# A change to a kernel

A Trainium2 kernel in Tile. Each change is traced through the code before it is run; then its result is given, and at the end why.

## The inputs

From the reference program:

~~~python
D_MODEL = 1024
BATCH = 1
SEQ = 1024
DEPTH = 1
D_RNN = D_MODEL
RNN_BLOCKS = 8
RNN_BLOCK_W = D_RNN // RNN_BLOCKS
CONV_RNN = 4
RG_LRU_C = 8.0
DIFF_HEADS = 4
DIFF_HEAD_DIM = 64
DIFF_QK = DIFF_HEADS * 2 * DIFF_HEAD_DIM
DIFF_WIDTH = DIFF_HEADS * 2 * DIFF_HEAD_DIM
FOX_HEADS = 8
FOX_HEAD_DIM = 64
FOX_WIDTH = FOX_HEADS * FOX_HEAD_DIM
N_BUCKETS = 32
MAX_EXACT = N_BUCKETS // 2
MAX_DISTANCE = 128
Q_BLOCK = 128
D_FF = ((8 * D_MODEL // 3 + 127) // 128) * 128
CONV_FFN = 3
N_BRANCH = 3
EPS = 1e-6
IN_WIDTHS = (D_RNN, D_RNN, DIFF_QK, DIFF_QK, DIFF_WIDTH, FOX_WIDTH, FOX_WIDTH, FOX_WIDTH, FOX_HEADS, N_BRANCH * D_MODEL)
N_IN = int(sum(IN_WIDTHS))
IN_SPLITS = tuple(int(v) for v in np.cumsum(IN_WIDTHS)[:-1])
MIX_WIDTH = 2 * D_MODEL
SSD_WIDTH = MIX_WIDTH // 2
SSD_HEAD_DIM = 64
SSD_HEADS = SSD_WIDTH // SSD_HEAD_DIM
SSD_GROUPS = 2
SSD_HEADS_PER_GROUP = SSD_HEADS // SSD_GROUPS
SSD_STATE = 128
SSD_CONV = 4
SSD_CHUNK = 128
HGRN_WIDTH = MIX_WIDTH // 4
def setup_inputs(seed=0):
    out = dict(first_inputs(seed))
    for name, value in second_inputs(seed + 1).items():
        if name != "x":
            out[name + "_2"] = value
    return out
def setup_inputs(seed=0):
    import zlib
    import numpy as np
    out = dict(_drawn_inputs(seed))
    spreads = {}
    factors = {'rg_b_r': 64.0,
     'rg_b_i': 55.795,
     'diff_lq1': 8.0,
     'diff_subln_g': 4.408,
     'gate_b': 8.0,
     'norm2_g': 4.648,
     'ffn_conv_b': 4.464,
     'ssd_d_2': 2.671}
    for name, (base, spread) in spreads.items():
        noise = np.random.default_rng([zlib.crc32(name.encode()), seed]).standard_normal(out[name].shape)
        drawn = base * np.exp(spread * noise) if base else spread * noise
        out[name] = __import__('jax').numpy.asarray(drawn.astype(out[name].dtype))
    for name, factor in factors.items():
        out[name] = (out[name] * factor).astype(out[name].dtype)
    return out
~~~

## The kernel

This version passes the check below. Parts that the changes do not touch are left out, as marked.

~~~python
import math
from contextlib import ExitStack, contextmanager
from itertools import chain, islice
import numpy as np
import concourse.bass as bass
import concourse.tile as tile
from concourse import mybir
F32 = mybir.dt.float32
F32R = mybir.dt.float32r
I32 = mybir.dt.int32
AF = mybir.ActivationFunctionType
ALU = mybir.AluOpType
AX = mybir.AxisListType
PSUM = bass.MemoryType.PSUM
DRAM = bass.MemoryType.DRAM
P = 128
T = 1024
NT = 8
D = 1024
# ... lines 20 to 31 left out
        return math.trunc(v / q) * q
    a = cut(math.pi / 2, 11)
    b = cut(math.pi / 2 - a, 11)
    return a, b, math.pi / 2 - a - b
def constants():
    i = np.arange(P)
    oh = np.zeros((32, T), np.float32)
    for n in range(T):
        oh[bucket(T - 1 - n), n] = 1.0
    mk = np.zeros((7, P, P), np.int32)
    for lv in range(7):
        b = 64 >> lv
        mk[lv] = (i[:, None] // (2 * b) == i[None, :] // (2 * b)) & (i[:, None] % (2 * b) < b) & (i[None, :] % (2 * b) >= b)
    eye = np.eye(P, dtype=np.float32)
    return {
        "ident": eye,
        "onehot": oh,
        "flip": np.ascontiguousarray(eye[::-1]),
        "cmask": np.where(i[:, None] >= i[None, :], 0.0, 1e30).astype(np.float32),
        "hmask": mk,
        "triu": np.where(i[:, None] <= i[None, :], 0.0, -3e38).astype(np.float32),
    }
class K:
    def __init__(s, tc, I, C, ctx):
        s.tc, s.nc, s.I, s.C, s.ctx = tc, tc.nc, I, C, ctx
        pool = lambda name, bufs, **k: ctx.enter_context(tc.tile_pool(name=name, bufs=bufs, **k))
        s.cst = pool("cst", 1)
        s.small = pool("small", 4)
# ... lines 60 to 84 stand in the diff
        for c in main:
            owed += c * ratio
            while owed > 0:
                got = next(fill, None)
                if got is None:
                    break
                owed -= got
        for _ in fill:
            pass
    def consts(s):
        nc = s.nc
        s.ident = s.cst.tile([P, P], F32, name="ident")
        s.mh = s.cst.tile([P, 1], F32, name="mh")
        nc.gpsimd.memset(s.mh, -0.5)
        s.one = s.cst.tile([P, 1], F32, name="one")
        nc.gpsimd.memset(s.one, 1.0)
    VEC = [
        ("rnn_conv_w", 32), ("rnn_conv_b", 8), ("rg_b_r", 8), ("rg_b_i", 8), ("rg_a", 8),
        ("gate_b", 24), ("diff_subln_g", 1),
        ("ffn_conv_w", 132), ("ffn_conv_b", 44),
        ("ssd_conv_w_2", 48), ("ssd_conv_b_2", 12), ("ssd_norm_w_2", 8), ("hgrn_norm_w_2", 4),
        ("s5_norm_w_2", 4), ("hgrn_lower_bounds_2", 4), ("s5_glu_b_2", 8), ("s5_d_2", 4),
    ]
    def vectors(s, vp):
        nc = s.nc
        rows = sum(r for _, r in s.VEC)
        nb = (rows + P - 1) // P
        s.cv = s.cst.tile([P, nb * P], F32, name="cv")
        s.col = {}
        raw = vp.tile([P, nb, P], F32, name="vraw")
        nc.gpsimd.memset(raw, 0.0)
        at = 0
# ... lines 117 to 128 left out
        for b in range(nb):
            t = s.tt()
# ... lines 131 to 135 left out
    def wload(s, src, shape):
        raw = s.wp.tile(shape, F32, name=s.nm("wr"), tag="wr", bufs=s.NW[0])
        s.nc.sync.dma_start(out=raw, in_=src)
        hi = s.wp.tile(shape, F32R, name=s.nm("wh"), tag="wh", bufs=s.NW[1])
        lo = s.wp.tile(shape, F32R, name=s.nm("wl"), tag="wl", bufs=s.NW[2])
        return s.split(raw, hi, lo, s.weng)
    NW = (3, 4, 4)
    def wc(s, src, c0, n=P):
        return s.wload(src[:, :, c0 : c0 + n], [P, src.shape[1], n])
# ... lines 145 to 159 left out
        ps = ps[:, half * 512 : half * 512 + 512]
# ... lines 161 to 165 left out
    def proj_c(s, ps, w, H, m=P):
# ... lines 167 to 178 left out
    def proj_cy(s, ps, w, H, m=P):
# ... lines 180 to 184 left out
                s.mm(ps[:m, f], a, h[:, k, :], k == 0, False)
                s.mm(ps[:m, f], a, l[:, k, :], False, False)
                s.mm(ps[:m, f], b, h[:, k, :], False, k == nk - 1)
            if k % 2:
                yield 2.6
    def proj_t(s, ps, w, H, t):
        h, l = (H[0], H[2]) if t < 4 else (H[1], H[3])
        c = (t % 4) * P
        for i, (k, whi, wlo) in enumerate(w):
            st, sp = i == 0, i == len(w) - 1
            a, b = h[:, k, c : c + P], l[:, k, c : c + P]
            s.mm(ps, a, whi, st, False)
            s.mm(ps, a, wlo, False, False)
            s.mm(ps, b, whi, False, sp)
    def slot(s, b=False, shape=(P, 8, 512)):
        return (s.hb if b else s.hp).tile(list(shape), F32R, name=s.nm("H"), tag="H")
    def newH(s):
        return [s.slot() for _ in range(4)]
    def rstd(s, ss, n, cols=1):
        nc = s.nc
        v = s.small.tile([P, cols], F32, name=s.nm("var"), tag=f"var{cols}")
        r = s.small.tile([P, cols], F32, name=s.nm("rstd"), tag=f"rstd{cols}")
        nc.gpsimd.tensor_scalar(out=v, in0=ss, scalar1=1.0 / n, scalar2=EPS, op0=ALU.mult, op1=ALU.add)
        for c in range(cols):
            nc.gpsimd.tensor_tensor(out=r[:, c : c + 1], in0=v[:, c : c + 1], in1=s.mh, op=ALU.pow)
        return r
    def to_H(s, xn, H, t, new=None):
# ... lines 212 to 218 stand in the diff
            for k in range(n):
                nc.tensor.transpose(ps[:, k * P : (k + 1) * P], xn[:, (k0 + k) * P : (k0 + k + 1) * P], s.ident)
            ps = ps.rearrange("p (k c) -> p k c", c=P)
            o = hi[:, k0 : k0 + n, c : c + P]
            nc.scalar.activation(o, ps, AF.Copy)
            nc.vector.tensor_tensor(out=lo[:, k0 : k0 + n, c : c + P], in0=ps, in1=o.bitcast(F32), op=ALU.subtract)
    def bcast(s, pool, src, n, name, bufs=1):
        t = pool.tile([P, n], F32, name=s.nm(name), tag=name, bufs=bufs)
        s.nc.sync.dma_start(out=t, in_=src.partition_broadcast(P))
        return t
    def norm(s, xt, G, pool, tag="xn", bufs=2):
        nc = s.nc
        xn = pool.tile([P, D], F32, name=s.nm("xn"), tag=tag, bufs=bufs)
        ss = s.sm("ssq")
        nc.scalar.activation(xn, xt, AF.Square, accum_out=ss)
        r = s.rstd(ss, D)
        nc.vector.scalar_tensor_tensor(out=xn, in0=xt, scalar=r, in1=G, op0=ALU.mult, op1=ALU.mult)
        return xn
    def stage_h1(s, p, bias):
        nc = s.nc
        w_in = s.I["w_in"][0].rearrange("(k p) c -> p k c", p=P)
        H = s.newH()
        G = None
        s.pre = []
        for t in range(NT):
            xt = p.tile([P, D], F32, name=s.nm("x"), tag="x", bufs=4)
            nc.sync.dma_start(out=xt, in_=s.I["x"][0, t * P : (t + 1) * P, :])
            if t == 0:
# ... lines 247 to 256 stand in the diff
            s.proj_h(ps, w, H, 1)
        return H
    def gates(s, p, H, out):
        nc = s.nc
        w_in = s.I["w_in"][0].rearrange("(k p) c -> p k c", p=P)
        gb = s.cst.tile([P, 24], F32, name="gbh")
        nc.vector.tensor_scalar(out=gb, in0=s.cv[:, s.col["gate_b"] : s.col["gate_b"] + 24], scalar1=0.5, scalar2=None, op0=ALU.mult)
        for j in range(24):
            w = s.wc(w_in, 5128 + j * P)
            ps = s.pp()
            yield from s.proj_cy(ps, w, H)
            g = p.tile([P, T], F32, name=s.nm("g"), tag="g", bufs=2)
            nc.scalar.activation(g, ps, AF.Tanh, bias=gb[:, j : j + 1], scale=0.5)
            nc.sync.dma_start(out=out[j], in_=g)
            yield 0.0
    def rnn(s, p, H, out, gates):
        nc = s.nc
        w_in = s.I["w_in"][0].rearrange("(k p) c -> p k c", p=P)
        v = lambda n: p.tile([P, 8], F32, name=n, bufs=1)
        av = s.cv[:, s.col["rg_a"] : s.col["rg_a"] + 8]
        sp = s.softplus(av, -1.0, lambda: p.tile([P, 8], F32, name=s.nm("sp"), tag=s.nm("sp")))
        nsp8, sp8 = v("nsp8"), v("sp8")
        nc.vector.tensor_scalar(out=sp8, in0=sp, scalar1=8.0, scalar2=None, op0=ALU.mult)
        nc.vector.tensor_scalar(out=nsp8, in0=sp, scalar1=-8.0, scalar2=None, op0=ALU.mult)
        gw = []
        for n in ("rg_w_r", "rg_w_i"):
            raw = p.tile([P, 8, P], F32, name=n + "raw", tag="a2", bufs=1)
            nc.sync.dma_start(out=raw, in_=s.I[n][0].rearrange("n c d -> c n d"))
            gw.append(s.split(raw, p.tile([P, 8, P], F32R, name=n + "h", bufs=1), p.tile([P, 8, P], F32R, name=n + "l", bufs=1)))
        big = lambda n, b, dt=F32: p.tile([P, T], dt, name=s.nm(n), tag=n, bufs=b)
        def conv(j):
            if j < 2:
                ps = s.pre[j][0]
            else:
                ps = s.pp()
                s.proj_c(ps, s.wc(w_in, j * P), H)
# ... lines 293 to 299 left out
        def ri(j, x):
            res = []
            for (wh, wl), bias in zip(gw, ("rg_b_r", "rg_b_i")):
                ps = s.pp()
# ... lines 304 to 325 left out
        def gate(j, r, h):
            ps = s.pp()
            s.proj_c(ps, s.wc(w_in, 1024 + j * P), H)
# ... lines 329 to 332 left out
        for g in range(5):
# ... lines 334 to 339 left out
            if g == 0:
                for _ in islice(gates, 5):
                    pass
# ... lines 343 to 371 left out
    def lam_and_bias(s, p, TBd):
# ... lines 373 to 379 left out
        for hf in range(2):
            t = s.tt()
# ... lines 382 to 388 left out
        for h in range(4):
# ... lines 390 to 393 left out
            for hf in range(2):
                t = s.tt()
# ... lines 396 to 411 left out
    def qk(s, p, w, H, scale, tag, res):
        nc = s.nc
        ps = s.pp()
# ... lines 415 to 418 left out
        for c, (r, o) in enumerate((halves, halves[::-1])):
            if l is not None:
                nc.scalar.activation(h[o, c, :], ps[r], AF.Copy, scale=scale)
            nc.scalar.activation(h[r, c, :], ps[r], AF.Copy, scale=scale)
            nc.vector.scalar_tensor_tensor(out=h[o, c, :] if l is None else l[r], in0=ps[r], scalar=scale, in1=h[r, c, :].bitcast(F32), op0=ALU.mult, op1=ALU.subtract)
        res.append((h, l))
    def att_proj(s, p, H, u, R):
        w_in = s.I["w_in"][0].rearrange("(k p) c -> p k c", p=P)
        base, i = (2048, u) if u < 4 else (3584, u - 4)
        res = []
        yield from s.qk(p, s.wc(w_in, base + i * P), H, -0.125, "q", res)
        yield from s.qk(p, s.wc(w_in, base + 512 + i * P), H, 1.0, "k", res)
        q, k = res
        if u % 2 == 0:
            s.V = [p.tile([P, NT, P], F32, name=s.nm("v"), tag="v", bufs=3) for _ in range(2)]
            w = s.wt(w_in, base + 1024 + i * P)
            for t in range(0, NT, 2):
                ps = s.pp()
# ... lines 437 to 452 left out
    def transpose_row(s, pt, w, nk):
        nc = s.nc
        for b0 in range(0, nk // P, 4):
            nb = min(4, nk // P - b0)
            t = s.tt()
            for b in range(nb):
                nc.tensor.transpose(t[:, b * P : b * P + P], w[:, (b0 + b) * P : (b0 + b + 1) * P], s.ident)
            t3 = t.rearrange("p (b c) -> p b c", c=P)
            if b0 == 0:
                nc.scalar.activation(pt[:, b0 : b0 + nb, :], t3[:, :nb, :], AF.Copy)
            else:
                nc.vector.tensor_copy(pt[:, b0 : b0 + nb, :], t3[:, :nb, :])
    def sm(s, n):
        return s.small.tile([P, 1], F32, name=s.nm(n), tag=n)
    def diff_steps(s, p, R, u, tb, nlam, g8, out):
        nc = s.nc
        q, k, v = R[u]
        def first(i, res):
            nk = (i + 1) * P
            E, S = [], []
            for c in range(2):
                ps = s.ss()
# ... lines 475 to 488 left out
        def second(i, e, r0, res):
# ... lines 490 to 492 left out
            o = s.tt()
            for b in range(i + 1):
                nc.tensor.matmul(out=o[:, :P], lhsT=pt[:, b, :], rhs=v[:, b, :], start=b == 0, stop=b == i)
            ob = p.tile([P, P], F32, name=s.nm("ob"), tag="ob", bufs=2)
            ssq = s.sm("ssqo")
            nc.scalar.activation(ob, o[:, :P], AF.Square, scale=r0, accum_out=ssq)
            rs = s.rstd(ssq, P)
            nc.vector.tensor_scalar(out=ob, in0=o[:, :P], scalar1=r0, scalar2=rs, op0=ALU.mult, op1=ALU.mult)
            res += [i, ob]
            yield 0.22 * (i + 1)
        def third(i, ob):
            t = s.tt()
            nc.tensor.transpose(t[:, :P], ob, s.ident)
# ... lines 506 to 525 left out
    def fox_forget(s, p, gp, H, out):
        nc = s.nc
        w_in = s.I["w_in"][0].rearrange("(k p) c -> p k c", p=P)
        ps = s.pp()
        s.proj_c(ps, s.wc(w_in, 5120, 8), H, 8)
# ... lines 531 to 536 left out
        rows = d.rearrange("h (c t) -> (h c) t", t=P)
        nc.sync.dma_start(out=d, in_=z)
        parts = wide()[:64].rearrange("p (n t) -> p n t", t=P)
        at = iter(range(NT))
        take = lambda: parts[:, next(at), :]
        x = take()
        nc.sync.dma_start(out=x, in_=rows)
# ... lines 544 to 550 left out
    def fox_steps(s, p, R, u, mask, csum, out):
# ... lines 552 to 554 left out
        for a in range(2):
            nb = p.tile([P, T], F32, name=s.nm("nb"), tag="nb", bufs=2)
            nc.sync.dma_start(out=nb, in_=csum[(u - 4) * 2 + a].partition_broadcast(P))
            nc.vector.tensor_scalar(out=nb, in0=nb, scalar1=-1.0, scalar2=None, op0=ALU.mult)
            NB.append(nb)
        def first(i, out):
            nk = (i + 1) * P
            res = []
            for a in range(2):
                ps = s.ss()
# ... lines 565 to 577 left out
            out += [i, res]
        def second(i, res, out):
            ob = p.tile([P, P], F32, name=s.nm("ob"), tag="ob", bufs=2)
            pts = []
            for e, _ in res:
                pt = p.tile([P, NT, P], F32, name=s.nm("pt"), tag="pt", bufs=2)
                s.transpose_row(pt, e, (i + 1) * P)
                pts.append(pt)
                yield 0.11 * (i + 1)
            o = s.tt()
            for a, (pt, (_, r0)) in enumerate(zip(pts, res)):
                oa = o[:, a * 64 : a * 64 + 64]
                for b in range(i + 1):
                    nc.tensor.matmul(out=oa, lhsT=pt[:, b, :], rhs=v[:, b, a * 64 : a * 64 + 64], start=b == 0, stop=b == i)
                nc.vector.tensor_scalar(out=ob[:, a * 64 : a * 64 + 64], in0=oa, scalar1=r0, scalar2=None, op0=ALU.mult)
                yield 0.22 * (i + 1)
            out += [i, ob]
        def third(i, ob):
            t = s.tt()
            nc.tensor.transpose(t[:, :P], ob, s.ident)
            yT = p.tile([P, P], F32, name=s.nm("yT"), tag="yT", bufs=2)
            nc.scalar.activation(yT, t[:, :P], AF.Copy)
            nc.sync.dma_start(out=out[:, i * P : i * P + P], in_=yT)
        yield from s.stages(first, second, third)
    def stage_branches(s, YR, YD, YF, G, MR, TBd):
        nc = s.nc
        GATES = (4, 3, 4, 2, 4, 3, 3, 0)
        with ExitStack() as x:
# ... lines 606 to 612 stand in the diff
                    s.vectors(vp)
                    for _ in bias:
                        pass
                gates = s.gates(gp, H, G)
# ... lines 617 to 623 stand in the diff
                g8 = c1.tile([P, 1], F32, name="g8")
                nc.vector.tensor_scalar(out=g8, in0=s.vec("diff_subln_g"), scalar1=1.0 - (0.8 - 0.6 * math.exp(0.0)), scalar2=None, op0=ALU.mult)
                p = x.enter_context(s.tc.tile_pool(name="att", bufs=1))
                s.pend = [None, None]
                R = {}
                for _ in s.att_proj(p, H, 0, R):
                    pass
                for u in range(8):
                    if u < 4:
                        tb = p.tile([P, T], F32, name=s.nm("tb"), tag="nb", bufs=2)
                        nc.sync.dma_start(out=tb, in_=TBd[u])
                        main = s.diff_steps(p, R, u, tb, s.nlam, g8, YD[u])
                    else:
                        main = s.fox_steps(p, R, u, mask, csum, YF[u - 4])
                    if u == 7:
                        main = chain(main, s.behind(), s.behind())
                    def fill():
                        if u == 1:
                            yield s.fox_forget(p, gp, H, csum)
                        if u < 7:
                            yield from s.att_proj(p, H, u + 1, R)
                        yield from islice(gates, 5 * GATES[u])
                        if u == 7:
                            yield from s.merge_rnn(gp, G, YR, YD, MR)
                    n = 10.4 * (GATES[u] + (2 if u < 7 else 8) + (2 if u in (1, 3, 5) else 0) + (1 if u == 1 else 0))
                    s.weave(main, fill(), n / (24.0 if u < 4 else 36.0))
    def merge_rnn(s, p, G, YR, YD, MR):
# ... lines 651 to 659 left out
        for d in range(NT):
            w = s.wc(src, d * P)
            g = big()
            nc.sync.dma_start(out=g, in_=G[d])
            ps = s.pp()
# ... lines 665 to 668 left out
    def load_Y(s, p, Y, bufs):
        y4 = [s.slot(False, (P, 2, 4, 512)) for _ in range(2)]
# ... lines 671 to 677 left out
    def merge(s, p, m, G, MR, Yt, YF, M):
        nc = s.nc
        nk = 4
        for b, wn in enumerate(("w_br_diff", "w_br_fox"), 1):
# ... lines 682 to 686 left out
            for d in range(NT):
                w = s.wc(src, d * P)
                g = p.tile([P, T], F32, name=s.nm("gl"), tag="g", bufs=3)
                nc.sync.dma_start(out=g, in_=G[b * 8 + d])
                if b == 1:
                    nc.sync.dma_start(out=m[:, d, :], in_=MR[d])
                ps = s.pp()
# ... lines 694 to 702 left out
    def wout(s, p, M, x2, H):
# ... lines 704 to 708 left out
        for c in range(2):
            w = s.wt(src, c * 256)
            for t in range(0, NT, 4):
                ps = s.pp().rearrange("p (t c) -> p t c", c=256)
# ... lines 713 to 718 left out
        xn = None
        late = []
        for t in range(NT):
            if t < NT:
                ps = s.pp()
# ... lines 724 to 726 left out
            if t:
                if t % 4 == 1:
                    H[t // 4], H[2 + t // 4] = (s.slot() for _ in range(2))
                if t < NT - 1:
                    s.to_H(xn, H, t - 1)
            if t < NT - 2:
                xn = s.norm(x2[:, t, :], G2, p, "g", 3)
            else:
                late.append(s.norm(x2[:, t, :], G2, s.wp, "wr", s.NW[0]))
            yield 6.1
        s.defer(H, late)
    def defer(s, H, late):
        def rest(new):
            for t, xn in enumerate(late, NT - len(late)):
                s.to_H(xn, H, t, new)
        s.rest = rest
    def stage_ffn(s, H, x2, x3, H3out=True):
# ... lines 744 to 747 left out
        with ExitStack() as x:
            p = x.enter_context(s.tc.tile_pool(name="ff", bufs=2))
# ... lines 750 to 752 left out
            def ups(g):
                act = s.slot(True, (P, 2, 2, T))
                for j in range(2):
                    f = 2 * g + j
                    U = []
                    ws = [(off, s.pp(), s.wc(up, (off + f) * P)) for off in (0, NF)] if f == 0 else []
                    for half in range(2):
                        for _, ps, w in ws:
                            s.proj_h(ps, w, H, half)
                        if ws and not half:
                            s.rest(s.ss)
                    for q, off in enumerate((0, NF)):
                        if ws:
                            ps = ws[q][1]
                        else:
                            ps = s.pp()
                            s.proj_c(ps, s.wc(up, (off + f) * P), H)
# ... lines 770 to 780 left out
            def downs(gs, acts):
# ... lines 782 to 785 left out
                rows, late = [], []
                for t in range(NT):
                    ps = s.ss()
# ... lines 789 to 799 left out
                    if last:
                        if t % 4 == 2:
                            H3[t // 4], H3[2 + t // 4] = (s.slot() for _ in range(2))
                        if t > 1:
                            s.to_H(rows[t - 2], H3, t - 2)
                        xf = s.norm(x2[:, t, :], Gf, p, "u", 4)
                        nc.sync.dma_start(out=x3[t], in_=xf)
                        if t < NT - 2:
                            rows.append(s.norm(xf, Gp, p, "u", 4))
                        else:
                            late.append(s.norm(xf, Gp, s.wp, "wr", s.NW[0]))
# ... lines 811 to 832 left out
    def ts(s, out, a, s1, op0, s2=None, op1=None):
        if op1 is None:
# ... lines 835 to 921 left out
    def s5_prep(s, p):
        nc = s.nc
        I = s.I
        new = lambda n, sh, tag=None: p.tile([P] + sh, F32, name="p_" + n, tag="p_" + (tag or n))
# ... lines 926 to 928 left out
        lr, li = new("lr", [16]), new("li", [16])
        for i, o in enumerate((lr, li)):
            t = s.pp()
# ... lines 932 to 934 left out
        step = new("step", [16])
# ... lines 936 to 938 left out
        br, bi = new("br", [16, 16], "W0"), new("bi", [16, 16], "W1")
        for o, n in ((br, "s5_b_re_2"), (bi, "s5_b_im_2")):
            nc.sync.dma_start(out=o, in_=I[n][0].rearrange("(q g) p h -> (g p) q h", g=2))
        cr, nci = new("cr", [16, 16]), new("nci", [16, 16])
        craw = new("craw", [4, 2, 64], "st")
        for o, n, sign in ((cr, "s5_c_re_2", 1.0), (nci, "s5_c_im_2", -1.0)):
# ... lines 945 to 947 left out
            t = s.pp()
# ... lines 949 to 955 left out
        mag, ang = new("mag", [16]), new("ang", [16])
# ... lines 957 to 961 left out
        PR, PI_ = new("PR", [16, 9]), new("PI", [16, 9])
        tm = new("tm", [16, 9])
# ... lines 964 to 974 left out
        f1, f2 = new("f1", [16]), new("f2", [16])
        for i in range(9):
            a, b = (new(n, [16], t) for n, t in zip((f"ph{i}", f"pi{i}"), (("nr", "den"), ("t1", "cor"), (None, None))[min(i, 2)]))
# ... lines 978 to 985 left out
        TB = [[new(f"T{k}{j}", [16, n]) for j in range(2)] for k, n in enumerate((16, 8))]
# ... lines 987 to 994 left out
        nr, den, cor, coi, t1 = (new(n, [16]) for n in ("nr", "den", "cor", "coi", "t1"))
# ... lines 996 to 1010 left out
        bbr, bbi = new("bbr", [16, 16]), new("bbi", [16, 16])
        tb = new("tb", [16, 16], "tw")
        bq = lambda X: X.unsqueeze(2).to_broadcast([P, 16, 16])
        s.cmul(bbr, bbi, bq(cor), bq(coi), br, bi, tb)
        zero = new("zero", [7 * 16], "tw")
# ... lines 1016 to 1019 left out
        def products(part):
# ... lines 1021 to 1027 left out
            CA = [p.tile([P, 2, 9, 16], F32, name=s.nm("p_CA"), tag=f"p_CA{j}") for j in range(2)]
# ... lines 1029 to 1038 left out
        W, CA = products(0)
        yield 0.3
        for part in range(8):
# ... lines 1042 to 1045 left out
            t = s.pp()
# ... lines 1047 to 1052 left out
            t = s.pp()
# ... lines 1054 to 1059 left out
            TC = [p.tile([P, 2, 8, 16], F32, name=s.nm("p_TC"), tag=f"p_W{j}") for j in range(2)]
# ... lines 1061 to 1070 left out
            if part < 7:
                W, CA = products(part + 1)
            yield 0.3
            yield 0.3
    def s5_core(s, p, H, YH, YL):
        nc = s.nc
        w_in = s.I["w_in_2"][0].rearrange("(k p) c -> p k c", p=P)
# ... lines 1078 to 1080 left out
        def front(i):
            ps = s.pp()
            w = s.wc(w_in, 4624 + i * P)
# ... lines 1084 to 1098 left out
        def core(i, UT):
            G, CA, TC = four("G", [2, 4, P], "GK", 2), four("CA", [2, 4, P], "CA"), four("TC", [2, 4, P], "TC")
            for o, d in ((G, s.s5G), (CA, s.s5CA), (TC, s.s5T)):
                nc.sync.dma_start(out=o, in_=d[i])
            xx = [s.tt(), s.tt()]
            for q in range(4):
                for g2 in range(2):
                    r = slice(g2 * 64, g2 * 64 + 64)
                    for j in range(2):
                        nc.tensor.matmul(out=xx[j][r, q * P : q * P + P], lhsT=G[:, j, q, r], rhs=UT[:, 2 * q + g2, :], start=True, stop=True)
# ... lines 1109 to 1131 left out
        def back(i, UT, KI, CA, S):
            ysb = four("ysb", [8, P], "a", 3)
            for g2 in range(2):
                t = s.tt()
# ... lines 1136 to 1167 left out
    def s5_gate(s, H, gate):
        w_in = s.I["w_in_2"][0].rearrange("(k p) c -> p k c", p=P)
        for c in range(2):
            w = s.wt(w_in, 5136 + c * 256)
            for t in range(0, NT, 2):
                ps = s.tt().rearrange("p (t c) -> p t c", c=256)
# ... lines 1174 to 1177 left out
    def s5_glu(s, p, gate, YH, YL, MIX):
        nc = s.nc
        I = s.I
# ... lines 1181 to 1184 left out
        for t in range(NT):
            ps = s.pp()
# ... lines 1187 to 1198 left out
            ss = s.sm("ssq")
            nc.scalar.activation(v[:, 512:], v[:, :512], AF.Square, accum_out=ss)
            r = s.rstd(ss, 512)
            nc.vector.scalar_tensor_tensor(out=v[:, :512], in0=v[:, :512], scalar=r, in1=W5, op0=ALU.mult, op1=ALU.mult)
            nc.sync.dma_start(out=MIX[t][:, 1536:2048], in_=v[:, :512])
    def stage_hgrn(s, H, MIX):
        nc = s.nc
        I = s.I
        w_in = I["w_in_2"][0].rearrange("(k p) c -> p k c", p=P)
        with ExitStack() as x:
            c1 = x.enter_context(s.tc.tile_pool(name="hgc", bufs=1))
            p = x.enter_context(s.tc.tile_pool(name="hg", bufs=1))
# ... lines 1211 to 1225 left out
            def front(hd):
                ps = s.pp()
                s.proj_c(ps, s.wc(w_in, 2576 + hd * P), H)
# ... lines 1229 to 1231 left out
                ps = s.pp()
                s.proj_c(ps, s.wc(w_in, 3088 + hd * P), H)
# ... lines 1234 to 1242 left out
            def values(hp):
                out = []
                for c0, func in ((3600, AF.Copy), (4112, AF.Silu)):
                    w = s.wt(w_in, c0 + hp * 256)
                    dst = p.tile([P, NT, 256], F32, name=s.nm("vg"), tag=f"vg{c0}", bufs=s.nvg)
                    for t in range(NT):
                        ps = s.pp()
# ... lines 1250 to 1255 left out
            def levels(hd):
# ... lines 1257 to 1259 left out
                for c in range(0, NT, 4):
                    t = s.tt()
# ... lines 1262 to 1266 left out
                for lv in range(7):
# ... lines 1268 to 1277 left out
                    for c in range(0, NT, 4):
                        t = s.tt()
# ... lines 1280 to 1284 left out
            def across(hd):
                q, k, cum, A = QK.pop(hd)
# ... lines 1287 to 1297 left out
                for c in range(0, NT, 4):
                    t = s.tt()
# ... lines 1300 to 1303 left out
                ob = p.tile([P, NT, P], F32, name=s.nm("ob"), tag="ob")
                S = None
                for c in range(NT):
                    vc = V[:, c, :]
                    o = s.tt()
# ... lines 1309 to 1311 left out
                    if c < NT - 1:
                        st = s.tt()
# ... lines 1314 to 1320 left out
                    ss = s.sm("ssq")
                    nc.scalar.activation(ob[:, c, :], o[:, :P], AF.Square, accum_out=ss)
                    r = s.rstd(ss, P)
                    nc.vector.scalar_tensor_tensor(out=ob[:, c, :], in0=o[:, :P], scalar=r, in1=GS[:, c, :], op0=ALU.mult, op1=ALU.mult)
                    yield 0.8
                nc.sync.dma_start(out=MIX[:, :, 1024 + hd * P : 1024 + hd * P + P].rearrange("t p d -> p t d"), in_=ob)
            s.nvg = 1
            for _ in front(0):
                pass
            z = s.ssd_z(p, H, s.z_d)
            for _ in islice(z, 6):
                pass
            s.weave(levels(0), values(0), 42.0 / 16)
            s.weave(across(0), front(1), 21.0 / 7)
            s.weave(levels(1), chain(front(2), s.ssd_dt(p, H, s.CL, s.CD, s.ac_d)), 31.0 / 16)
            s.weave(across(1), islice(z, 6), 15.0 / 7)
            s.weave(levels(2), values(1), 42.0 / 16)
            s.weave(across(2), front(3), 21.0 / 7)
            s.weave(levels(3), islice(z, 8), 21.0 / 16)
            s.weave(across(3), z, 12.0 / 7)
    def ssd_z(s, p, H, z_d):
        w_in = s.I["w_in_2"][0].rearrange("(k p) c -> p k c", p=P)
        for c in range(4):
            w = s.wt(w_in, c * 256)
            for t in range(NT):
                ps = s.pp()
# ... lines 1347 to 1349 left out
                s.nc.sync.dma_start(out=z_d[t][:, c * 256 : c * 256 + 256], in_=zt)
                yield 2.6
    def ssd_xbc(s, p, H, xs_d, bc_d, bt_d):
        nc = s.nc
        w_in = s.I["w_in_2"][0].rearrange("(k p) c -> p k c", p=P)
        for j in range(12):
            ps = s.pp()
            w = s.wc(w_in, 1024 + j * P)
# ... lines 1358 to 1370 left out
            if j >= 8:
                nc.sync.dma_start(out=bc_d[:, :, j - 8, :].rearrange("c p t -> p c t"), in_=xc.rearrange("p (c t) -> p c t", t=P))
            if j < 10:
                xt = p.tile([P, NT, P], F32, name=s.nm("sxt"), tag="sxt", bufs=2)
                for c in range(0, NT, 4):
                    t = s.tt()
                    for q in range(4):
                        nc.tensor.transpose(t[:, q * P : q * P + P], xc[:, (c + q) * P : (c + q + 1) * P], s.ident)
                    nc.scalar.activation(xt[:, c : c + 4, :], t.rearrange("p (a b) -> p a b", b=P), AF.Copy)
                o = xs_d[:, :, j * P : j * P + P] if j < 8 else bt_d[:, :, (j - 8) * P : (j - 7) * P]
                nc.sync.dma_start(out=o.rearrange("t p d -> p t d"), in_=xt)
            yield 11.0
    def ssd_dt(s, p, H, CL, CD, ac_d):
        nc = s.nc
        w_in = s.I["w_in_2"][0].rearrange("(k p) c -> p k c", p=P)
        new = lambda n, sh: p.tile(sh, F32, name="dt_" + n)
        ps = s.pp()
        s.proj_c(ps, s.wc(w_in, 2560, 16), H, 16)
        z16 = new("z16", [16, T])
# ... lines 1390 to 1392 left out
        z = new("z", [P, P])
        nc.sync.dma_start(out=z, in_=zd)
        col = new("col", [16, 2])
        nc.sync.dma_start(out=col[:, 0:1], in_=s.I["ssd_dt_bias_2"].rearrange("o h -> h o"))
        nc.sync.dma_start(out=col[:, 1:2], in_=s.I["ssd_a_log_2"].rearrange("o h -> h o"))
        rep = new("rep", [16, 16, NT])
        nc.vector.tensor_copy(rep, s.ident[:16, :16].unsqueeze(2).to_broadcast([16, 16, NT]))
        t = s.tt()
        nc.tensor.matmul(out=t[:, :2], lhsT=rep.rearrange("p h c -> p (h c)"), rhs=col, start=True, stop=True)
        ba = new("ba", [P, 2])
        nc.vector.tensor_copy(ba, t[:, :2])
        a = new("a", [P, 1])
# ... lines 1405 to 1407 left out
        dt = s.softplus(z, 1.0, lambda: new(s.nm("sp"), [P, P]))
        ac, de, ea = new("ac", [P, P]), new("de", [P, P]), new("ea", [P, P])
        s.ts(de, dt, a, ALU.mult)
        nc.vector.tensor_tensor_scan(ac, s.one.to_broadcast([P, P]), de, 0.0, ALU.mult, ALU.add)
        nc.sync.dma_start(out=ac_d, in_=ac)
# ... lines 1413 to 1415 left out
        t = s.tt()
        for i, X in enumerate((dt, ac, de, ea)):
            nc.tensor.transpose(t[:, i * P : i * P + P], X, s.ident)
        nc.vector.tensor_copy(CL.rearrange("p i c -> p (i c)"), t)
        nc.vector.tensor_copy(z, ea[:, P - 1 : P].to_broadcast([P, P]))
        t = s.tt()
        nc.tensor.matmul(out=t[:, :P], lhsT=z, rhs=s.ident, start=True, stop=True)
        nc.vector.tensor_copy(CD, t[:, :P])
        yield 8.0
    def ssd_chunks(s, p, CL, CD, ac_d, xs_d, z_d, bc_d, bt_d, MIX):
        nc = s.nc
        I = s.I
        big = lambda n, b: p.tile([P, 1024], F32, name=s.nm(n), tag=n, bufs=b)
        hc = lambda X: X.rearrange("p (h c) -> p h c", c=NT)
        col = lambda i, c, n: hc(CL[:, i, :])[:, :, c].unsqueeze(2).to_broadcast([P, 16, n])
        h3 = lambda X, n: X.rearrange("p (h n) -> p h n", n=n)
        cs = {}
        def load(c):
            BC = p.tile([P, 4, P], F32, name=s.nm("sBC"), tag="sBC", bufs=2)
            nc.sync.dma_start(out=BC, in_=bc_d[c])
            M = p.tile([P, 16, P], F32, name=s.nm("sM"), tag="sM", bufs=2)
            nc.sync.dma_start(out=M, in_=ac_d.rearrange("(h c) t -> c h t", c=NT)[c].partition_broadcast(P))
            xs, zt = big("sxs", 2), big("szt", 2)
            nc.sync.dma_start(out=xs, in_=xs_d[c])
            Bt = p.tile([P, 256], F32, name=s.nm("sBt"), tag="sBt", bufs=2)
            nc.sync.dma_start(out=Bt, in_=bt_d[c])
            nc.sync.dma_start(out=zt, in_=z_d[c])
            return M, BC, xs, Bt, zt
        def bc(BC):
            t = s.tt()
# ... lines 1446 to 1450 left out
        def prep(c, SC, M, BC, xs, Bt, zt):
            for h in range(16):
                nc.vector.scalar_tensor_tensor(out=M[:, h, :], in0=M[:, h, :], scalar=hc(CL[:, 1, :])[:, h, c : c + 1], in1=tri, op0=ALU.add, op1=ALU.min)
# ... lines 1454 to 1464 left out
        d16 = s.bcast(p, I["ssd_d_2"][0], 16, "sd")
# ... lines 1466 to 1470 left out
        for c in range(NT):
# ... lines 1472 to 1474 left out
            yd = s.ss()
# ... lines 1476 to 1482 left out
            if c:
                yo = s.ss()
# ... lines 1485 to 1493 left out
            if c < NT - 1:
                st = s.ss()
# ... lines 1496 to 1500 left out
                else:
                    nc.gpsimd.tensor_tensor(out=h3(H2, 64), in0=h3(Hs, 64), in1=hc(CD)[:, :, c].unsqueeze(2).to_broadcast([P, 16, 64]), op=ALU.mult)
# ... lines 1503 to 1506 left out
            ss = s.small.tile([P, 2], F32, name=s.nm("ssq2"), tag="ssq2")
            for g in range(2):
                nc.scalar.activation(zt[:, g * 512 : g * 512 + 512], y[:, g * 512 : g * 512 + 512], AF.Square, accum_out=ss[:, g : g + 1])
            r = s.rstd(ss, 512, 2)
# ... lines 1511 to 1513 left out
            nc.sync.dma_start(out=MIX[c][:, 0:1024], in_=y)
            s.ssd_done = c + 1
            yield 0.0
    def mix_rows(s, p, MIX, k0, ts, Mx):
        for t in ts:
            assert k0 or t < s.ssd_done
            row = p.tile([P, D], F32, name=s.nm("mrow"), tag="mrow", bufs=2)
            s.nc.sync.dma_start(out=row, in_=MIX[t][:, k0 * P : k0 * P + D])
            if t % 4 == 0:
                Mx[t // 4], Mx[2 + t // 4] = (s.slot() for _ in range(2))
            s.to_H(row, Mx, t)
            yield 0.9
    def out_part(s, p, MIX, acc_d, Mx2):
        src = s.I["w_out_2"][0].rearrange("(k p) c -> p k c", p=P)
        Mx = [None] * 4
        for c in range(4):
            w = s.wt(src[:, 8:16, :], c * 256)
            for t in range(0, NT, 2):
                if c == 0:
                    yield from s.mix_rows(p, MIX, 8, (t, t + 1), Mx)
                if c == 3 and t >= 4:
                    yield from s.mix_rows(p, MIX, 0, (t - 4, t - 3), Mx2)
                ps = s.tt().rearrange("p (t c) -> p t c", c=256)
                for q in range(2):
                    s.proj_t(ps[:, q, :], w, Mx, t + q)
                o = p.tile([P, 2, 256], F32, name=s.nm("ao"), tag="ao", bufs=2)
                s.nc.scalar.activation(o, ps, AF.Copy)
                s.nc.sync.dma_start(out=acc_d[t : t + 2, :, c * 256 : c * 256 + 256].rearrange("t p c -> p t c"), in_=o)
                yield 5.2
        yield from s.mix_rows(p, MIX, 0, range(4, 7), Mx2)
    def stage_out(s, p, MIX, acc_d, x3, out, Mx):
        nc = s.nc
        src = s.I["w_out_2"][0].rearrange("(k p) c -> p k c", p=P)
        acc = p.tile([P, NT, D], F32, name="oacc", bufs=1)
        def first(c, w, ts):
            for t in ts:
                ps = s.tt().rearrange("p (t c) -> p t c", c=256)
                for q in range(2):
                    s.proj_t(ps[:, q, :], w, Mx, t + q)
                o = acc[:, t : t + 2, c * 256 : c * 256 + 256]
                s.add(o, ps, o)
        w = [s.wt(src[:, 0:8, :], c * 256) for c in (0, 1)]
        for t in range(NT):
            nc.sync.dma_start(out=acc[:, t, :], in_=acc_d[t])
        Gp = s.bcast(p, s.I["post_norm_w_2"][0], D, "gpost")
        for ts in ((0, 2), (4,), (6,)):
            for c in range(2):
                first(c, w[c], ts)
            if ts[0] == 0:
                for _ in s.mix_rows(p, MIX, 0, (7,), Mx):
                    pass
        w = [s.wt(src[:, 0:8, :], c * 256) for c in (2, 3)]
        for t in range(NT):
            xt = p.tile([P, D], F32, name=s.nm("x3"), tag="x3", bufs=2)
            nc.sync.dma_start(out=xt, in_=x3[t])
            ps = s.tt()
            for c in range(2):
                s.proj_t(ps[:, c * 256 : c * 256 + 256], w[c], Mx, t)
            s.add(acc[:, t, 512:], ps, acc[:, t, 512:])
            y = p.tile([P, D], F32, name=s.nm("oy"), tag="oy", bufs=2)
            ss = s.sm("ssq")
            nc.scalar.activation(y, acc[:, t, :], AF.Square, accum_out=ss)
            r = s.rstd(ss, D)
            nc.vector.scalar_tensor_tensor(out=y, in0=acc[:, t, :], scalar=r, in1=Gp, op0=ALU.mult, op1=ALU.mult)
            s.add(y, y, xt)
            nc.sync.dma_start(out=out[t], in_=y)
    def block1(s, X3):
        YR = s.scratch("yr_d", [8, P, T])
        YD = s.scratch("yd_d", [4, P, T])
        YF = s.scratch("yf_d", [4, P, T])
        G = s.scratch("g_d", [24, P, T])
        MR = s.scratch("mr_d", [8, P, T])
        TBd = s.scratch("tb_d", [4, P, T])
        pool = lambda n, b=1: s.tc.tile_pool(name=n, bufs=b)
        s.stage_branches(YR, YD, YF, G, MR, TBd)
# ... lines 1589 to 1601 stand in the diff
        xs_d = s.scratch("xs_d", [NT, P, 1024])
        s.z_d = s.scratch("z_d", [NT, P, 1024])
        bc_d = s.scratch("bc_d", [NT, P, 4, P])
        bt_d = s.scratch("bt_d", [NT, P, 256])
# ... lines 1606 to 1612 stand in the diff
                    with pool("s5") as p:
                        core = s.s5_core(p, H, YH, YL)
                        with pool("sx") as px:
                            xbc = s.ssd_xbc(px, H, xs_d, bc_d, bt_d)
                            next(core)
                            next(xbc)
                            s.rest(s.tt)
                            s.weave(islice(core, 13), xbc, 132.0 / 142)
                        pg = late.enter_context(s.tc.tile_pool(name="s5gt", bufs=1, side="right"))
                        gate = pg.tile([P, NT, 512], F32, name="s5gate")
                        s.weave(core, s.s5_gate(H, gate), 42.0 / 40)
                    with pool("s5g") as p:
                        s.s5_glu(p, gate, YH, YL, MIX)
# ... lines 1626 to 1641 stand in the diff
        s.s5_scratch()
        H = s.block1(X3)
        s.block2(H, X3, out)
NAMES = """x norm1_g w_in rnn_conv_w rnn_conv_b rg_w_r rg_b_r rg_w_i rg_b_i rg_a diff_lq1 diff_lk1 diff_lq2 diff_lk2
diff_subln_g rel_bias fox_b_f gate_b w_br_rnn w_br_diff w_br_fox w_out norm2_g ffn_up ffn_conv_w ffn_conv_b ffn_down
final_g pre_norm_w_2 post_norm_w_2 w_in_2 w_out_2 ssd_conv_w_2 ssd_conv_b_2 ssd_dt_bias_2 ssd_a_log_2 ssd_d_2
ssd_norm_w_2 hgrn_lower_bounds_2 hgrn_norm_w_2 s5_lambda_re_2 s5_lambda_im_2 s5_log_step_2 s5_b_re_2 s5_b_im_2
s5_c_re_2 s5_c_im_2 s5_d_2 s5_glu_w_2 s5_glu_b_2 s5_norm_w_2""".split()
def kernel(**inputs):
    import concourse.bacc as bacc
    from concourse.bass_utils import run_bass_kernel_spmd
    nc = bacc.Bacc("TRN2", target_bir_lowering=False, num_devices=1)
    arrays, I, C = {}, {}, {}
    for group, src in ((I, {n: inputs[n] for n in NAMES}), (C, constants())):
        for name, a in src.items():
            a = np.ascontiguousarray(a)
            full = ("in_" if group is I else "const_") + name
            arrays[full] = a
            group[name] = nc.dram_tensor(full, a.shape, mybir.dt.from_np(a.dtype), kind="ExternalInput").ap()
    out = nc.dram_tensor("out_0_dram", (1, T, D), F32, kind="ExternalOutput").ap()
    with tile.TileContext(nc) as tc:
        with ExitStack() as ctx:
            K(tc, I, C, ctx).run(out[0].rearrange("(t p) d -> t p d", p=P))
    r = run_bass_kernel_spmd(nc, [arrays], core_ids=[0])
    return r.results[0]["out_0_dram"]
~~~

## The check

Each version is built for the chip and then run in the instruction-level simulator with its race detector on. The run must end, and the outputs must be finite and agree with the reference within bounds. A version can fail by a data race, a semaphore race, a deadlock, NaN or inf, wrong values, a read of memory that it has not written, or a refusal by the build. The simulator fills memory that was never written with NaN and refuses most reads of bytes that still belong to an earlier tile. Tile gives a tile its slot at its first write; tiles of one tag take their slots in the order in which the code first writes them, while other ready work may be reordered; a deadlock over slots is found when the kernel is built. The race detector takes semaphore waits and drains, with what follows from them, as order. Queue order serves between TensorE's matmuls and transposes, except in the row-tile case below; on another engine it does not order a compute instruction's write after an earlier compute instruction's read, whatever the distance. It also counts as data races, when nothing orders them, two engines on one PSUM bank and 32-partition quadrant, reads included; two matmuls from different row tiles of one tiling mode into one bank and quadrant; and two Pool instructions in which different Q7 cores both read or both write the same 16 partitions, the cores being counted from each operand's start partition. A wait on an engine's compute instruction covers its earlier compute instructions. Most reads of SBUF or PSUM bytes last written under another tensor's name are refused, padding included.

## Change 1, to the kernel above

~~~diff
--- before.py
+++ after.py
@@ -60,25 +60,37 @@
         s.wp = pool("wp", 4)
         s.hp = pool("hp", 4)
         s.dram = pool("dram", 1, space=DRAM)
-        s.n = 0
-        s.weng = None
+        s.lower = pool("lower", 1, space=PSUM)
+        s.n = s.npp = 0
+        s.weng = s.single = None
+        s.rows = s.pp
     def nm(s, base):
         s.n += 1
         return f"{base}_{s.n}"
     def scratch(s, name, shape):
         return s.dram.tile(shape, F32, name=name, tag=name)
     @contextmanager
-    def banks(s, pp, ss, tt):
-        assert 2 * pp + 2 * ss + tt <= 8
-        s.nb = {"pp": pp, "ss": ss, "tt": tt}
-        with s.tc.tile_pool(name=s.nm("psum"), bufs=1, space=PSUM) as s.psum:
+    def banks(s, ss, tt):
+        assert 2 * ss + tt <= 4
+        with s.tc.tile_pool(name=s.nm("psum"), bufs=1, space=PSUM) as s.upper:
+            s.nss, s.ntt, s.lend = ss, tt, 0
             yield
+    def pair(s, pool, tag, n):
+        return pool.tile([P, 1024], F32, name=s.nm(tag), tag=tag, bufs=n)
     def pp(s):
-        return s.psum.tile([P, 1024], F32, name=s.nm("pp"), tag="pp", bufs=s.nb["pp"])
+        s.npp += 1
+        return s.pair(s.lower, "pp", 2) if s.npp % (2 + s.lend) < 2 else s.ss()
     def ss(s):
-        return s.psum.tile([P, 1024], F32, name=s.nm("ss"), tag="ss", bufs=s.nb["ss"])
+        return s.pair(s.upper, "ss", s.nss) if s.nss else s.pair(s.lower, "pp", 2)
     def tt(s):
-        return s.psum.tile([P, 512], F32, name=s.nm("tt"), tag="tt", bufs=s.nb["tt"])
+        if s.single is not None:
+            if not s.single:
+                ps = [s.pp(), s.pp()]
+                s.single = [None] * 4 + [p[:, h * 512 : h * 512 + 512] for p in ps for h in range(2)]
+            t = s.single.pop(0)
+            if t is not None:
+                return t
+        return s.upper.tile([P, 512], F32, name=s.nm("tt"), tag="tt", bufs=s.ntt)
     @staticmethod
     def weave(main, fill, ratio):
         owed = 0.0
@@ -212,7 +224,7 @@
         nc = s.nc
         hi, lo = (H[0], H[2]) if t < 4 else (H[1], H[3])
         c = (t % 4) * P
-        new = new or (s.pp if s.nb["pp"] else s.tt)
+        new = new or s.rows
         n = 4 if new == s.tt else 8
         for k0 in range(0, 8, n):
             ps = new()
@@ -247,10 +259,10 @@
                 nc.sync.dma_start(out=s.ident, in_=s.C["ident"])
                 G = s.bcast(p, s.I["norm1_g"][0], D, "g1")
             if t == 4:
-                s.pre = [(s.pp(), s.wc(w_in, j * P)) for j in range(2)]
+                s.pre = [(s.pair(s.lower, "pp", 2), s.wc(w_in, j * P)) for j in range(2)]
             if t in (4, 5):
                 s.proj_h(*s.pre[t - 4], H, 0)
-            s.to_H(s.norm(xt, G, p, "xn", 4), H, t, s.tt if t > 4 and t % 2 else s.pp)
+            s.to_H(s.norm(xt, G, p, "xn", 4), H, t, s.pp if t < 4 else s.tt if t > 4 and t % 2 else s.ss)
             if t in (1, 3):
                 next(bias, None)
         for ps, w in s.pre:
@@ -606,7 +618,8 @@
             gp = x.enter_context(s.tc.tile_pool(name="gt", bufs=2))
             csum = s.scratch("csum", [8, T])
             pool = lambda n, b=1: s.tc.tile_pool(name=n, bufs=b)
-            with s.banks(3, 0, 2):
+            with s.banks(1, 2):
+                s.lend = 1
                 with pool("h1", 2) as p, pool("vecs") as vp, pool("lamb") as lp:
                     bias = s.lam_and_bias(lp, TBd)
                     H = s.stage_h1(p, bias)
@@ -617,7 +630,7 @@
                 with pool("rnn") as p:
                     for _ in s.rnn(p, H, YR, gates):
                         pass
-            with s.banks(2, 1, 2):
+                s.lend = 0
                 c1 = x.enter_context(s.tc.tile_pool(name="attc", bufs=1))
                 mask = c1.tile([P, P], F32, name="cmask")
                 nc.sync.dma_start(out=mask, in_=s.C["cmask"])
@@ -1589,13 +1602,14 @@
         with ExitStack() as x:
             s.hb = x.enter_context(pool("hb", 2))
             acc = x.enter_context(pool("x2p", 1)).tile([P, NT, T], F32, name="acc")
-            with s.banks(4, 0, 0):
+            with s.banks(2, 0):
+                s.lend = 2
                 M, H = [None] * 4, [None] * 4
                 with pool("s5p", 1) as sp, pool("mg", 1) as p:
                     s.weng = s.nc.gpsimd
                     s.weave(chain(s.merge(p, acc, G, MR, s.Yd, YF, M), s.wout(p, M, acc, H)), s.s5_prep(sp), 11 / 125.0)
-            s.weng = None
-            with s.banks(2, 2, 0):
+                s.weng = None
+                s.lend = 0
                 return s.stage_ffn(H, acc, X3)
     def block2(s, H, X3, out):
         MIX = s.scratch("mix_d", [NT, P, 2 * D])
@@ -1606,7 +1620,7 @@
         s.ac_d = s.scratch("ac_d", [P, P])
         acc_d = s.scratch("acc_d", [NT, P, D])
         pool = lambda n: s.tc.tile_pool(name=n, bufs=1)
-        with s.banks(2, 0, 4):
+        with s.banks(0, 4):
             with pool("s5y") as yp:
                 YH, YL = (yp.tile([P, 4, T], F32R, name=n) for n in ("s5yh", "s5yl"))
                 with ExitStack() as late:
@@ -1626,16 +1640,18 @@
             c1 = s.ctx.enter_context(pool("sdc"))
             s.CL, s.CD = c1.tile([P, 4, P], F32, name="sCL"), c1.tile([P, P], F32, name="sCD")
             s.stage_hgrn(H, MIX)
-        Mx = [None] * 4
-        with s.banks(0, 2, 4), pool("ob") as po:
-            with pool("sd") as p:
-                ssd = s.ssd_chunks(p, s.CL, s.CD, s.ac_d, xs_d, s.z_d, bc_d, bt_d, MIX)
-                fill = s.out_part(po, MIX, acc_d, Mx)
-                for _ in islice(fill, 6):
-                    pass
-                s.weave(ssd, fill, 84.0 / 59)
-        with s.banks(0, 0, 8), pool("ot") as p:
-            s.stage_out(p, MIX, acc_d, X3, out, Mx)
+            Mx = [None] * 4
+            s.rows = s.tt
+            with pool("ob") as po:
+                with pool("sd") as p:
+                    ssd = s.ssd_chunks(p, s.CL, s.CD, s.ac_d, xs_d, s.z_d, bc_d, bt_d, MIX)
+                    fill = s.out_part(po, MIX, acc_d, Mx)
+                    for _ in islice(fill, 6):
+                        pass
+                    s.weave(ssd, fill, 84.0 / 59)
+            s.single = []
+            with pool("ot") as p:
+                s.stage_out(p, MIX, acc_d, X3, out, Mx)
     def run(s, out):
         X3 = s.scratch("x3_d", [NT, P, D])
         s.consts()
~~~

### Trace

1. Hunks in order.
 - `__init__`: adds a permanent PSUM pool `lower`, the counter `npp`, `single=None` and `rows=s.pp`.
 - `banks(ss, tt)`: opens only an `upper` pool and asserts 2*ss+tt <= 4. It resets `lend` to 0.
 - `pp`, `ss`, `tt`: `pp` takes tag "pp" (2 slots x 2 banks) in `lower`, or borrows `ss`. `ss` falls back to `lower` when `nss` is 0. `tt` can hand out bank halves of pp pairs.
 - `to_H`: the default source becomes `s.rows`.
 - `stage_h1`: the two `pre` pairs come straight from `lower`. `to_H` uses pp for t<4, then ss or tt.
 - `stage_branches`: one `banks(1, 2)` covers both phases, with `lend` 1 then 0.
 - `block1`: one `banks(2, 0)` covers both phases, with `lend` 2 then 0.
 - `block2`: one `banks(0, 4)`, then `rows = s.tt`, then `single = []`.

2. Does the bank total fit? `lower` holds 2 x 4096 B = 4 banks. The upper pool holds 2+2 = 4 for (1,2), 4 for (2,0) and 4 for (0,4). The total is 8 of 8 banks of 2 KiB. The tag "pp" is always asked for with `bufs` 2 and the same shape, so `lower` never grows.

3. Can `lower` get a tag while an inner pool is open? `wp` and `small` already get their tags ("wr", "ssq") after inner pools such as "h1" are opened, so this use has the same form. It is in another memory, but nothing printed sets PSUM apart.

4. `stage_h1`, by hand. `lend` = 1, so `s.npp % 3 < 2` selects lower. The calls for t=0..3 give npp 1 lower, 2 ss, 3 lower, 4 lower. At t=4 both lower slots go to `pre[0]` and `pre[1]`. Their first writes are the `proj_h` calls at t=4 and t=5, after the earlier `to_H` reads can release the slots. While `pre` is held, t=4 and t=6 use ss, and t=5 and t=7 use tt in two groups of 4 blocks. No call in this loop asks for a third lower pair. Before the change, two of three pp slots were held and one rotated. Now ss is the one that rotates, so the capacity is equal.

5. Is `n` right for each source? `n = 4 if new == s.tt else 8` compares bound methods by equality. With `s.ss` or `s.pp`, 8 x 128 = 1024 columns fill a pair. With `s.tt`, or `s.rows = s.tt`, 4 x 128 = 512 columns fill one bank. All four sources match their shapes.

6. Can `rnn` starve on a slot? After `stage_h1`, npp is 4 unless a hidden line calls pp. The next calls go ss, lower, lower, ss. `conv(0)` and `conv(1)` read `pre`, whose matmuls were complete in `stage_h1`, so their readers need no new PSUM slot. Any three consecutive pp calls hold three distinct slots, as before. A tile held in ss across the next three calls would be worse off than before. `islice(gates, 5)` runs four projection yields plus the final one, so that gate is traced to its evacuation. The loop's other lines are left out and nothing printed holds such a tile.

7. Attention phase. `lend = 0` makes `npp % 2 < 2` always true, so pp has 2 slots, ss 1 and tt 2. These are exactly the earlier `banks(2, 1, 2)`. The line is indented into the same `with`, so `s.upper` is still open. The first attention tile in ss waits only for the previous ss tile's accessors.

8. `block1`, `lend = 2`: `npp % 4 < 2` gives two lower and two ss pairs in turn, four in all, as before. If `merge` holds one pair open while `s5_prep` takes four more, the fifth call returns to the same tag but finds its other slot usable after a short evacuation. No circle of waits follows. No printed code here asks for tt, and `ntt` was 0 before too.

9. FFN: `s.lend = 0` and `s.weng = None` precede `stage_ffn`. The f == 0 case takes two lower pairs for `ws`. `s.rest(s.ss)` uses the two ss slots, so the held pairs do not block it. That equals the old `banks(2, 2, 0)`.

10. `block2`, first part: `banks(0, 4)` leaves pp 2 and tt 4, as before. `s.rest(s.tt)` takes tt with n = 4. In `ssd_chunks`, `yd`, `yo` and `st` call `s.ss()`, and with `nss` = 0 they get lower pairs, two slots as in the old `banks(0, 2, 4)`. `out_part` uses only tt, and its `mix_rows` takes `s.rows = s.tt`, so no new user competes for those two slots.

11. `stage_out` with `single = []`. Call 1 refills with two pp pairs, then four `None` entries give upper tiles for calls 1-4 (ts (0, 2), both c). Calls 5 and 6 are `mix_rows` for t=7, on the halves of pair 0. Calls 7 and 8 are ts (4,), on the halves of pair 1. Call 9 refills. Calls 9-12 are upper: ts (6,) twice, then t=0 and t=1. Calls 13-16 use the halves of two more pairs for t=2..5. Call 17 refills again and 17-18 are upper.

12. Do the two halves collide? Each half is 512 fp32 = 2048 B, one whole bank. The Trainium skill's PSUM page gives collisions, and the clearing by a first matmul, per bank. A matmul into half 1 therefore neither clears half 0 nor collides with the reader of half 0. Each half is written in full before it is read: `proj_t` fills 2 x 256 columns and the transposes fill 4 x 128. The view's `.rearrange("p (t c) -> p t c", c=256)` splits 512 as 2 x 256, and its readers are still ACT and DVE.

13. Can reuse of a pair form a cycle? The pairs of calls 13-16 wait for the accessors of calls 5-8. Those are transposes of a row already in DRAM and projections with Mx and w already loaded. `MIX[7]` is written by the ended `ssd` generator. None of these needs a later PSUM tile.

14. The third refill makes two pp tiles that nobody writes. A slot is given at the first write, so they take none and nothing reads them. How the builder treats an untouched tile's release is not shown, which is a small residual doubt.

15. Are old values or names exposed? Every `pair` and tt tile gets a fresh name. `proj_c` with m = 8 or 16 writes rows `:m`; its readers are partly hidden but unchanged. No accumulation is seen to rely on the state of a fresh pool, since every printed group begins with start true.

16. Weighing: the slot counts match the old phases, and the borrowed turns keep the capacity. The riskiest new access is a half pair given out as tt. It is closed by `p[:, h * 512 : h * 512 + 512]`, which is exactly one bank. What remains is a hidden long-held tile in `rnn` and the untouched pairs. The forecast is that the version passes.

Verdict before the run: it passes the check (chance of passing: 86 in 100).

### Result

The version passed the check.

## Why change 1 passed

A near version deadlocked:

~~~text
DeadlockException: Deadlock detected!
Tile ss_75_369 (needed by I-370, InstMatmult from kernel.py::232) is waiting for a slot of tag 'ss' of pool 'psum_1' (bufs=1); all of that tag's slots are held by ss_50_254.
Tile wh_126_724 (needed by I-726, InstActivation from kernel.py::164) is waiting for a slot of tag 'wh' of pool 'wp' (bufs=4); all of that tag's slots are held by wh_105_563, wh_119_660, wh_52_257, wh_56_264.
Tile wr_152_958 (needed by I-959, InstDMACopy from kernel.py::150) is waiting for a slot of tag 'wr' of pool 'wp' (bufs=3); all of that tag's slots are held by wr_125_722, wr_136_804, wr_140_862.
[cut]
~~~

From that version to this one:

~~~diff
--- before.py
+++ after.py
@@ -260,8 +260,8 @@
                 G = s.bcast(p, s.I["norm1_g"][0], D, "g1")
             if t == 4:
-                s.pre = [(s.pp(), s.wc(w_in, j * P)) for j in range(2)]
+                s.pre = [(s.pair(s.lower, "pp", 2), s.wc(w_in, j * P)) for j in range(2)]
             if t in (4, 5):
                 s.proj_h(*s.pre[t - 4], H, 0)
-            s.to_H(s.norm(xt, G, p, "xn", 4), H, t, s.tt if t > 4 and t % 2 else s.pp)
+            s.to_H(s.norm(xt, G, p, "xn", 4), H, t, s.pp if t < 4 else s.tt if t > 4 and t % 2 else s.ss)
             if t in (1, 3):
                 next(bias, None)
~~~

The easiest place to break was `stage_h1`, where the two `s.pre` pairs stay open. Their first half is computed at t = 4 and 5. Their second half is `s.proj_h(ps, w, H, 1)` after the loop, and it needs rows 4 to 7 of H.

In the near version both pairs came from `s.pp()`. With `lend` = 1, rows 0 to 3 use npp 1 to 4. The pre pairs are then npp 5 and 6, and 5 % 3 = 2 puts `pre[0]` in the single ss slot. Row 4 takes npp 7 (lower), row 5 takes tt, and row 6 takes npp 8, which is 8 % 3 = 2, so ss again.

The message says `ss_75_369` waits with `bufs=1` for `ss_50_254`. The name counter fits: after `ss_50`, `w` takes 51 to 53, the next pair 54, and its weights start at 55, which gives the held `wh_52` and `wh_56`. Row 6 waits for `pre[0]`, and `pre[0]` waits for row 6. The wr wait is likely a consequence.

Here `s.pair(s.lower, "pp", 2)` pins both pairs in lower, and rows 4 and 6 use `s.ss`, which no held tile occupies. The deciding rule, a slot kept until its tile's last accessor, comes from the message and the checker's slot rule.

On a chip. No chip run of this version is shown, and a pass in the simulator leaves that open.

The trace in hindsight. The forecast was right. Step 4 decided it: both lower slots go to `pre`, and no call in the loop asks for a third. It did not work out what the modulo would have done with `s.pp()` there. Recounted: npp 1 to 4 for rows 0 to 3, then in `stage_out` 18 tt calls with refills at 1, 9 and 17.

Step 16 names the half pairs as the riskiest access; the near run shows the held pairs were at least as fragile. Steps 6, 8 and 15 rested partly on left-out lines, and step 3 on an analogy with `wp` and `small`. The pass settles, for the build and the simulator, the late tags of `lower`, the hidden long-held tile in `rnn`, and the unwritten pairs of step 14.

To carry over. When a counter shares allocations among PSUM pools, run it over each tile held past later calls: no call that the tile's last use waits for may need the slot it holds. Pin the held tiles to one pool and send the rotating ones to another.
